# A change to a kernel

A Trainium2 kernel in raw Bass. Each change is traced through the code before it is run; then its result is given, and at the end why.

## The inputs

From the reference program:

~~~python
D_MODEL = 1024
BATCH = 1
SEQ = 512
DEPTH = 1
DEC_BATCH = 8
DEC_SEQ = 8
PAST_LEN = 1024
PAGE_SIZE = 128
HEAD_DIM = 64
ATTN_HEADS = 8
DILATED_GROUPS = ((128, 1), (512, 4), (2048, 16))
N_GROUPS = 3
ATTN_WIDTH = ATTN_HEADS * HEAD_DIM
RWKV_HEADS = 8
RWKV_WIDTH = RWKV_HEADS * HEAD_DIM
DECAY_LORA = 64
ICLR_LORA = 64
GATE_LORA = 128
D_FF = 2816
Q_BLOCK = 128
RMS_EPS = 1e-6
LN_X_EPS = 64e-5
ATTN_COLS = N_GROUPS * 3 * ATTN_WIDTH
SHIFT_SPLITS = (RWKV_WIDTH, 2 * RWKV_WIDTH, 3 * RWKV_WIDTH, 3 * RWKV_WIDTH + DECAY_LORA, 3 * RWKV_WIDTH + DECAY_LORA + ICLR_LORA)
SHIFT_COLS = 3 * RWKV_WIDTH + DECAY_LORA + ICLR_LORA + GATE_LORA
GATE_COLS = 2 * D_MODEL
IN_COLS = ATTN_COLS + SHIFT_COLS + GATE_COLS
kernel_name = 'hybrid_dilated_rwkv7_decoder_step'
~~~

The reference program's inputs, by name, type and shape:

~~~text
x_prompt: float32 [1, 512, 1024]
x_sample: float32 [8, 8, 1024]
cache_kv_w128: float32 [1, 8, 128, 2, 8, 64]
cache_kv_w512: float32 [1, 8, 512, 2, 8, 64]
cache_kv_w2048: float32 [1, 8, 1024, 2, 8, 64]
state_wkv: float32 [1, 8, 8, 64, 64]
state_shift: float32 [1, 8, 1792]
ffn1_norm: float32 [1, 1024]
ffn1_w_gate: float32 [1, 1024, 2816]
ffn1_w_up: float32 [1, 1024, 2816]
ffn1_w_down: float32 [1, 2816, 1024]
mix_norm: float32 [1, 1024]
w_in: float32 [1, 1024, 8448]
attn_q_norm: float32 [1, 3, 64]
attn_k_norm: float32 [1, 3, 64]
rwkv_mu: float32 [1, 1792]
rwkv_w0: float32 [1, 512]
rwkv_w_lora_up: float32 [1, 64, 512]
rwkv_a0: float32 [1, 512]
rwkv_a_lora_up: float32 [1, 64, 512]
rwkv_g_lora_up: float32 [1, 128, 512]
rwkv_k_k: float32 [1, 512]
rwkv_k_a: float32 [1, 512]
rwkv_r_k: float32 [1, 8, 64]
rwkv_ln_gain: float32 [1, 512]
rwkv_ln_bias: float32 [1, 512]
w_branch_attn: float32 [1, 512, 1024]
w_branch_rwkv: float32 [1, 512, 1024]
w_out: float32 [1, 1024, 1024]
ffn2_norm: float32 [1, 1024]
ffn2_w_gate: float32 [1, 1024, 2816]
ffn2_w_up: float32 [1, 1024, 2816]
ffn2_w_down: float32 [1, 2816, 1024]
~~~

## The kernel

This version passes the check below. Parts that the changes do not touch are left out, as marked.

~~~python
from contextlib import ExitStack
import numpy as np
import concourse.bass as bass
from concourse import mybir
F32 = mybir.dt.float32
F32R = mybir.dt.float32r
ALU = mybir.AluOpType
ACT = mybir.ActivationFunctionType
AX = mybir.AxisListType
D, FF = 1024, 2816
SEQ, DB, DS = 512, 8, 8
NS = DB * DS
NT = SEQ + NS
# ... lines 14 to 17 left out
CT = 4
# ... lines 19 to 23 left out
C0 = float(np.exp(-0.5))
# ... lines 25 to 28 left out
KOFF = (0, 320, 832)
NKEY = 1344
W8, W11 = KD * 128, HALF * 128
P_FFN1, P_RW, P_CT, P_ATT, P_MRG, P_OUT, P_FFN2 = 0, 30, 31, 45, 63, 67, 71
N_PAIR = 101
COLS = {}
_n = 0
for _name, _w in (("g1", 8), ("gm", 8), ("g2", 8), ("mu", 14), ("w0", 4), ("a0", 4), ("kk", 4), ("ka", 4), ("rk", 4),
                  ("lng", 4), ("lnb", 4), ("qg", 3), ("kg", 3), ("slp", 8), ("sls", 4), ("eps", 3), ("lnc", 4)):
    COLS[_name] = _n
    _n += _w
NPAR = _n
KCOL = {}
# ... lines 42 to 48 stand in the diff
CFIRST = 3 * 128
XL = KD // 2
PIECE = (15, 18, 16)
N_PIECE = 8 + 28 + 64
QKV_ORDER = ((0, 0), (1, 2), (2, 2), (1, 0), (2, 0), (0, 1), (1, 1), (2, 1), (0, 2))
AHEAD = 5
NORMS = (0, 3, 5, 4, 6, 7)
FILL = {"norm": 9, "tokens": (11, 1, 1, 0), "bonus": 2, "products": 3, "level": (3, 2, 2, 2, 2), "mv": 3, "xk": 2,
        "chunk": (1, 1, 1, 1, 1, 1, 1, 1), "tail": (3, 2)}
RW_UNITS = [("lora", 0, 0), ("lora", 0, 1)] + [("mix", 0, n) for n in range(3)]
for _ct in range(CT):
    RW_UNITS += [("gate", _ct, n) for n in range(3)] + [("mix", _ct + 1, n) for n in range(3) if _ct + 1 < CT] + [("gate", _ct, 3)]
LEVELS = ("m4", "m8", "m16", "m32", "m64")
NMASK = 512 + NKEY
def constants():
    c = np.zeros((128, NCONST), np.float32)
    def put(name, a):
        o, w = KCOL[name]
        c[:a.shape[0], o:o + w] = a
    def both(m):
        return np.concatenate([m[:64, :64], m[64:, 64:]])
    r = np.arange(128)
    t, s = r[:, None], r[None, :]
    put("ident", np.eye(128))
    put("ones", np.ones((128, 128)))
    put("bones", (t // 64 == s // 64))
    for b in (2, 4, 8, 16, 32, 64):
        m = (t // b == s // b) & (t % b >= b // 2) & (s % b < b // 2)
        put("m%d" % b, both(m))
        if b == 2:
            put("m2T", both(m.T))
    put("id2", (t % 64 == s[:, :64]))
    put("SU", both((t // CH == s // CH) & (t < s)))
    put("IU", (t // CH == s // CH) & (t <= s))
# ... lines 83 to 89 stand in the diff
    put("reset", np.broadcast_to(reset, (128, NT)))
    m = np.zeros((128, NMASK), np.float32)
    def negdist(dist, ok):
        return np.where(ok, -dist, NEG)
    res, sub = np.arange(128)[:, None] // 32, np.arange(128)[:, None] % 32
    key = np.arange(32)[None, :]
    for e in range(4):
        for g in (1, 2):
            d = 4 * (32 * e + sub - key)
            o = 256 - 64 * (e + 1) + 32 * (g - 1)
            m[:, o:o + 32] = negdist(d, (d >= 0) & (d % GROUPS[g][1] == 0) & (d <= GROUPS[g][0]))
    key = np.arange(128)[None, :]
    for o, back in ((256, 0), (384, 128)):
        d = back + 4 * sub + res - key
        m[:, o:o + 128] = negdist(d, (d >= 0) & (d <= 128))
    row = np.arange(128)
    b, tt = (row // 16)[:, None], (row % 8)[:, None]
    o = 512
    for g in range(3):
# ... lines 109 to 111 left out
        kb, kt = (np.arange(64) // 8)[None, :], (np.arange(64) % 8)[None, :]
# ... lines 113 to 115 left out
def sample_positions(g):
    p = np.arange(PASTS[g])
    return p if g < 2 else p[p % 16 < DS]
class Own:
    def __init__(self, eng, sem):
        self.eng, self.sem, self.base, self.k = eng, sem, 0, 0
    def __call__(self, ins):
        ins.then_inc(self.sem, 1)
# ... lines 124 to 126 left out
        self.saved, self.per = self.base + self.k, per
# ... lines 128 to 131 left out
class Drained:
    def __init__(self, eng):
        self.eng = eng
    def __call__(self, ins):
        self.eng.drain()
def build(nc, t):
    ctx = ExitStack()
    sems = {}
    def sem(name):
        if name not in sems:
            sems[name] = ctx.enter_context(nc.semaphore(name))
        return sems[name]
    def sb(c, name, shape, dt=F32):
        return c.enter_context(nc.sbuf_tensor(name, shape, dt))
    with ctx:
# ... lines 147 to 152 left out
        ps = ctx.enter_context(nc.psum_tensor("ps", [128, 8, 512], F32))
# ... lines 154 to 157 left out
        def K(name, rows=128):
            o, w = KCOL[name]
            return con[0:rows, o:o + w]
# ... lines 161 to 176 left out
        QKV = sb(ctx, "qkv", [128, 3, 3, NT])
        early = QKV[:, :, :, :].rearrange("p g k n -> p (g k n)")
        with ExitStack() as c:
            LR, LM, ZZ, XX, XT = ([sb(c, "%s%d" % (n, h), [128, 512]) for h in range(2)]
                                  for n in ("lraw", "lmask", "zz", "xx", "xt"))
            PR = [sb(c, "praw%d" % i, [128, NT]) for i in range(2)]
            UR, UK = sb(c, "u_r", [128, NT]), sb(c, "u_k", [128, NT])
            UW, UG = sb(c, "u_wa", [128, NT]), sb(c, "u_g", [128, NT])
            SW, AA, CC, CX = (sb(c, n, [128, NT]) for n in ("sw", "aa", "cum", "cumx"))
            EP, EM, TT = (sb(c, n, [128, NT]) for n in ("exp_p", "exp_m", "tmp"))
            FM = early[:, 0:5 * NT].rearrange("p (a n) -> p a n", a=5)
            KA, BH, KH, RH, UV = (FM[:, i] for i in range(5))
            TOK = sb(c, "tok", [128, 4, 4, 128])
# ... lines 190 to 195 left out
            SV, SVP = sb(c, "sv", [128, CT, 5, NS]), sb(c, "svp", [128, CT, DB])
            SH, SH0 = sb(c, "sh", [128, SHT, 9]), sb(c, "sh0", [128, SHT, DB])
            GL = sb(c, "gl", [128, 512])
        with ExitStack() as c:
# ... lines 200 to 202 left out
            VT, VR = sb(c, "vtok", [128, 4, 128]), sb(c, "vres", [128, 2, 4, 128])
            QP = sb(c, "qperm", [128, SEQ])
            VS = sb(c, "vsam", [64, 3, 128])
            PB = sb(c, "probs", [128, 2, 2, 512])
# ... lines 207 to 209 left out
            SPT = sb(c, "spt", [128, 12, 128])
            MSK, MSC = sb(c, "amask", [128, NMASK]), sb(c, "amask_scaled", [128, 2, 512])
            QB = sb(c, "qblk", [128, 3, DB, 32])
            QA = sb(c, "qall", [128, 3, 128])
            KV = [sb(c, "kv%d" % i, [128, 1152]) for i in range(DB)]
            OS = sb(c, "osam", [128, 256])
            ON = work[:, :, :].rearrange("p a n -> p (a n)")[:, 1792:2304].rearrange("p (n d) -> p n d", n=4)
# ... lines 217 to 222 left out
        SUU = flat(W1)[0:64]
        TOS = [a[0:64, 0:512] for a in (CC, CX, EM, EP)]
        SPREAD = [[a[0:64, 0:512] for a in p] for p in ((UR, UK), (PR[0], PR[1]))]
        SXK, SU0 = XK[:, 0:256], SW[:, 0:256]
        SST = TOK[:, :, :, :].rearrange("p a t n -> p a (t n)")
# ... lines 228 to 234 left out
        def load_unit(sp, P, par_, src, words):
            if not (isinstance(P, int) and P == 0):
                sp.wait_ge(lo_done, 2 * P - 1 + par_)
            sp.dma_start(w_raw[par_][:, 0:words], src).then_inc(loaded[par_], 16)
# ... lines 239 to 252 left out
        def unit_slice(par_, a_hi, a_lo, kw, k, nk, b):
            wk = slice(kw * 128, (kw + 1) * 128)
# ... lines 255 to 271 left out
        def rsqrt_act(own, src, ry, i):
            eps, n = ROOT[i]
            own(nc.scalar.activation(two(ry), src, ACT.Ln, bias=P1("eps", eps), scale=1.0 / n))
            nc.scalar.activation(ry, ry, ACT.Exp, scale=-0.5, bias=P1("lnc", i)).then_inc(sem("rsqrt_guess"), 1)
            own.eng.drain()
        def rsqrt_dve(own, dve, count, src, ry, rt, i):
# ... lines 278 to 280 left out
            nc.vector.scalar_tensor_tensor(two(rt), src, n * (RMS_EPS, KK_EPS, LN_EPS)[eps], two(rt), ALU.add, ALU.mult)\
# ... lines 282 to 291 left out
        NRT = (nrt_first[:, :], nrt[:, :], GI[0][:, 1, :])
        ACC = (None, nrt_first, mA)
        def add_square(dve, m, k):
            dve.wait_ge(sem("sq_ready"), 8 * m + k + 1)
            nc.vector.tensor_tensor(ACC[m][:, :], ACC[m][:, :], SQ[m][k % 2][:, :], ALU.add).then_inc(sem("sq_added"), 1)
            dve.drain()
        def sum_all(pe, m):
            pe.wait_ge(sem("sq_added"), 7 * m)
            for c in range(2):
                last = nc.tensor.matmul(ps[:, 4 + c, 0:HC], K("ones"), ACC[m][:, c * HC:(c + 1) * HC], start=True, stop=True)
            last.then_inc(sem("sq_summed"), 8)
        def square(act, m, k, q):
            out = SQ[m][q]
            if m:
                if k == 0:
                    out = ACC[m]
                elif k >= 3:
                    act.wait_ge(sem("sq_added"), 7 * (m - 1) + k - 2)
            elif k >= 2:
# ... lines 311 to 313 left out
        def sum_squares(pe, m, k, q, start=False, stop=False):
            pe.wait_ge(sem("sq_ready"), 8 * m + k + 1)
            for c in range(2):
                last = nc.tensor.matmul(ps[:, 4 + c, 0:HC], K("ones"), SQ[m][q][:, c * HC:(c + 1) * HC], start=start, stop=stop)
# ... lines 318 to 540 left out
        def rows_of(h):
            return slice(64 * h, 64 * h + 64)
        def tile_of(a, T, h):
            return a[64 * h:64 * h + 64, T * 128:(T + 1) * 128]
        def rwkv_pe(pe):
# ... lines 546 to 551 left out
            def fill(slices):
                nonlocal filled
                for _ in range(slices):
                    i, k = 5 + filled // KD, filled % KD
                    if i == len(RW_UNITS):
                        return
                    P, q = P_RW + i // 2, i % 2
                    if k == 0:
                        unit_wait(pe, P, q)
                    last = unit_slice(q, h_hi, h_lo, k, k, KD, 2 * q)
                    if k == KD - 1:
                        last.then_inc(unit_done, 1)
                    filled += 1
            for cc in range(2):
                for c2 in range(2):
# ... lines 567 to 688 left out
                    for h in range(2):
                        for T in range(4):
                            for e in range(2):
                                last = nc.tensor.matmul(ps[rows_of(e), 7, T * 128 + 64 * h:T * 128 + 64 * h + 64],
                                                        cols(XT[h])(T, e), MV[rows_of(e), T, rows_of(h)], start=True, stop=True)
# ... lines 694 to 696 left out
                    for T in range(4):
                        for e in range(2):
                            tok = slice(64 * e, 64 * e + 64)
# ... lines 700 to 703 left out
                    for e in range(2):
                        rows = rows_of(e)
                        for T in range(4):
                            for h in range(2):
                                o = ps[rows_of(h), IN_BANK[e], 64 * T:64 * T + 64]
                                nc.tensor.matmul(o, TOK[rows, 2, T, rows_of(h)], TOK[rows, 3, T, rows_of(h)], start=(T == 0),
                                                 stop=False, skip_group_check=True)
                                last = nc.tensor.matmul(o, TOK[rows, 1, T, rows_of(h)], W1[rows, T, rows_of(h)], start=False, stop=False,
                                                        skip_group_check=True)
# ... lines 713 to 715 left out
                    for ch in range(1, NCH):
                        e, T = ch % 2, ch // 2
                        pe.wait_ge(sem("st_ready"), 1 + NCH * ct + ch)
                        nc.tensor.matmul(ps[:, IN_BANK[e], 64 * T:64 * T + 64], GG[:, e, T, :], ST[:, ch, :], start=False, stop=True,
                                         skip_group_check=True).then_inc(sem("ds_done"), 1)
                        if ch == 1:
                            for h in range(2):
                                rows = rows_of(h)
                                for k in range(4):
                                    nc.tensor.matmul(ps[rows, 5, k * 128:(k + 1) * 128], TOK[:, 3, k, rows],
                                                     LM[h][:, k * 128:(k + 1) * 128], start=(k == 0), stop=False, skip_group_check=True)
                        for h in range(2):
                            rows = rows_of(h)
                            nc.tensor.matmul(ps[rows, 5, ch * 64:ch * 64 + 64], ST[rows, ch, :], RH[rows, ch * 64:ch * 64 + 64],
                                             start=False, stop=False, skip_group_check=True)
                        if ch in (1, 3):
# ... lines 732 to 734 left out
                            for k in range(4):
                                for h in range(2):
                                    last = nc.tensor.matmul(ps[rows_of(h), 6, 64 * k:64 * k + 64], TOK[rows_of(half), 0, k, rows_of(h)],
                                                            XT[h][rows_of(half), 64 * k:64 * k + 64], start=True, stop=True)
# ... lines 739 to 742 left out
                    for h in range(2):
                        for ch in range(NCH):
                            e, T = ch % 2, ch // 2
                            last = nc.tensor.matmul(ps[64 * e:64 * e + 64, 6 + h, 64 * T:64 * T + 64],
                                                    XK[rows_of(h), 256 * e + 64 * T:256 * e + 64 * T + 64], ST[rows_of(h), ch, :], start=True, stop=True)
                        last.then_inc(sem("u_done"), 1)
                    fill(FILL["tail"][0])
                    for h in range(2):
                        rows = rows_of(h)
                        pe.wait_ge(sem("u_ready"), 2 * ct + h + 1)
                        for T in range(4):
                            last = nc.tensor.matmul(ps[rows, 5, T * 128:(T + 1) * 128], UU[:, T, rows], LR[h][:, T * 128:(T + 1) * 128],
                                                    start=False, stop=True, skip_group_check=True)
# ... lines 756 to 758 left out
        def rwkv_act(act, own):
            def take(kind, ct, n):
# ... lines 761 to 768 left out
                nc.scalar.activation(SH[:, tile, :], PR[e % 2][:, SEQ - 1:NT:DS], ACT.Copy).then_inc(sem("shift_kept"), 1)
# ... lines 770 to 790 left out
            for cc in range(2):
                for c2 in range(2):
# ... lines 793 to 818 left out
                    nc.scalar.activation(SV[:, ct], FM[:, :, SEQ:NT], ACT.Copy)
                    nc.scalar.activation(SVP[:, ct], EP[:, SEQ + DS - 1:NT:DS], ACT.Copy).then_inc(sem("sv_kept"), 1)
# ... lines 821 to 862 left out
        def rwkv_dve(dve, own):
# ... lines 864 to 868 left out
            def mix(kind, ct, n, out):
# ... lines 870 to 875 left out
                s, so = (a[:, SEQ:NT].rearrange("p (b t) -> p b t", t=DS) for a in (p, out))
                V.tensor_tensor(so[:, :, 1:DS], s[:, :, 0:DS - 1], s[:, :, 1:DS], ALU.subtract)
                own(V.tensor_tensor(so[:, :, 0], SH0[:, tile, :], s[:, :, 0], ALU.subtract))
                V.scalar_tensor_tensor(out, out, mu, p[:, :], ALU.mult, ALU.add).then_inc(sem("mixed"), 1)
# ... lines 880 to 887 left out
            for cc in range(2):
                for c2 in range(2):
# ... lines 890 to 894 left out
                    own(V.tensor_tensor_scan(CC[:, :], K("reset"), SW[:, :], 0.0, ALU.mult, ALU.add))
# ... lines 896 to 898 left out
                    own(V.scalar_tensor_tensor(UK[:, :], BH, 1.0, UK[:, :], ALU.add, ALU.mult))
# ... lines 900 to 922 left out
                    def mask(name):
                        return K(name).unsqueeze(1).to_broadcast([128, 4, 64])
                    n_d = [0, 0]
                    def evac_d(h, ins):
                        ins.then_inc(sem("mat_d%d" % h), 1)
# ... lines 928 to 932 left out
                    for h in range(2):
# ... lines 934 to 937 left out
                        V.tensor_tensor(by_tile(XX[h][:, :]), by_tile(XX[h][:, :]), mask("id2"), ALU.add)
                        my(h)
                        V.tensor_tensor(by_tile(XT[h][:, :]), by_tile(XT[h][:, :]), mask("id2"), ALU.add)
# ... lines 941 to 943 left out
                    for lv in range(5):
                        n = 2 + 3 * lv
                        if lv < 4:
# ... lines 947 to 951 left out
                            for h in range(2):
# ... lines 953 to 957 left out
                                evac_d(h, V.tensor_tensor(XX[h][:, 0:256], XX[h][:, 0:256], ps[:, 4 + (2 * n + 2 + h) % 4, 0:256], ALU.add))
                                evac_d(h, V.tensor_tensor(XT[h][:, 0:256], XT[h][:, 0:256], ps[:, 4 + (2 * n + 4 + h) % 4, 0:256], ALU.add))
                        else:
                            for h in range(2):
                                dve.wait_ge(sem("mat_done%d" % h), NPROD * ct + n + 2)
                                my(h)
                                evac_d(h, V.tensor_tensor(XT[h][:, 0:256], XT[h][:, 0:256], ps[:, 4 + (2 * n + 2 + h) % 4, 0:256], ALU.add))
                    for n, out, m in ((NPROD - 3, ZZ, "SU"), (NPROD - 2, LR, "IU"), (NPROD - 1, LM, "IU")):
                        for h in range(2):
# ... lines 967 to 970 left out
                            else:
                                a, b = (v.rearrange("p (t n) -> p t n", t=4) for v in (a, b))
                                evac_d(h, V.tensor_tensor(a, b, K(m).unsqueeze(1).to_broadcast([128, 4, 128]), ALU.mult))
# ... lines 974 to 977 left out
                    for h in range(2):
                        rows = rows_of(h)
                        ins = V.tensor_tensor(GG[rows, :, :, rows], ps[rows, 5:7, :].rearrange("p e (t n) -> p e t n", n=128)[:, :, :, rows],
                                              K("id2")[rows].unsqueeze(1).unsqueeze(1).to_broadcast([64, 2, 4, DH]), ALU.add)
                    ins.then_inc(sem("gg_evac"), 1)
# ... lines 983 to 994 left out
                    for h in range(2):
                        dve.wait_ge(sem("u_done"), 2 * ct + h + 1)
                        V.tensor_tensor(UU[:, :, rows_of(h)], ps[:, 6 + h, 0:256].rearrange("p (t n) -> p t n", n=DH),
                                        W1[:, :, rows_of(h)], ALU.add).then_inc(sem("u_ready"), 1)
# ... lines 999 to 1003 left out
        HEADS = [(ct, h) for ct in range(CT) for h in range(2)]
        def hc(ct, h):
            return slice(128 * ct + 64 * h, 128 * ct + 64 * h + 64)
        def mc(ct, h):
            return slice(256 * h + 64 * ct, 256 * h + 64 * ct + 64)
        def ahead_pe(pe, of, state):
            def fill(slices):
                if of == CT:
                    return
                for _ in range(slices):
                    n, k = state[0] // KD, state[0] % KD
                    P, q = at_unit(of, n)
                    if k == 0:
                        unit_wait(pe, P, q)
                        if of or n:
                            Pb, qb = at_unit(of, n - 1)
                            pe.wait_ge(evac[qb], Pb + 1)
                    last = unit_slice(q, h_hi, h_lo, k, k, KD, FBANK)
                    if k == KD - 1:
                        last.then_inc(unit_done, 1)
                    state[0] += 1
            return fill
        def rwsam_pe(pe, fill):
            def heads(bank, lhs, rhs, where=mc):
                for ct, h in HEADS:
                    last = nc.tensor.matmul(ps[0:64, bank, where(ct, h)], lhs(ct, h), rhs(ct, h), start=True, stop=True)
                last.then_inc(sem("smat"), 1)
            def scores(bank, a, b):
                for ct, h in HEADS:
                    last = nc.tensor.matmul(ps[0:64, bank + h, 64 * ct:64 * ct + 64], SV[rows_of(h), ct, a, :], SV[rows_of(h), ct, b, :],
# ... lines 1034 to 1037 left out
            def tm(a):
                return lambda ct, h: a[:, hc(ct, h)]
            for i, a in enumerate((0, 1, 2, 4)):
                for ct in range(CT):
                    last = nc.tensor.transpose(ps[0:64, 4 + i, 128 * ct:128 * ct + 128], SV[:, ct, a, :], K("ident"))
# ... lines 1043 to 1062 left out
            scores(4, 1, 3)
            pe.wait_ge(sem("s_dve"), 1)
            scores(6, 2, 3)
            fill(2)
            pe.wait_ge(sem("s_dve"), 2)
            heads(2, mm(SMK), tm(TOS[3]), hc)
            pe.wait_ge(sem("s_dve"), 3)
            for ct, h in HEADS:
                last = nc.tensor.matmul(ps[rows_of(h), 5, 64 * ct:64 * ct + 64], TOS[0][:, hc(ct, h)], SXT[:, mc(ct, h)],
                                        start=True, stop=True)
            last.then_inc(sem("smat"), 1)
            fill(2)
            pe.wait_ge(sem("s_act"), 4)
# ... lines 1076 to 1086 stand in the diff
            for ct in range(CT):
                last = nc.tensor.transpose(ps[0:64, 7, 128 * ct:128 * ct + 128], SU0[:, 64 * ct:64 * ct + 64], K("ident"))
            last.then_inc(sem("smat"), 1)
            fill(2)
            pe.wait_ge(sem("s_dve"), 6)
            for h in range(2):
                for ct in range(CT):
# ... lines 1094 to 1113 stand in the diff
            act.wait_ge(unit_done, units_until(P, q))
            if of:
                if n in (1, 2):
                    act.wait_ge(sem("far_v_stored"), 16 * of)
                elif n >= AHEAD:
                    act.wait_ge(sem("kv_stored"), 32 * of)
            nc.scalar.activation(two(QKV[:, g, kind, :]), bank2(bank), ACT.Copy).then_inc(evac[q], 1)
            act.drain()
        def next_hi(act, of, n):
            P, q = at_unit(of, n)
            split_hi(act, P + 1, q, W8)
        def rwsam_act(act, own):
            def take(need, out, src):
                act.wait_ge(sem("smat"), need)
                nc.scalar.activation(out, src, ACT.Copy).then_inc(sem("s_act"), 1)
                act.drain()
            nc.scalar.preload_act_table_set("natural_log_exp_and_others")
            for i in range(2):
                act.wait_ge(sem("s_tr"), i + 1)
                nc.scalar.activation(TOS[i], ps[0:64, 4 + i, :], ACT.Copy).then_inc(sem("s_tok_a"), 1)
# ... lines 1134 to 1147 left out
            nc.scalar.activation(o_rw[:, :, SEQ:NT], ps[:, 4, 0:256].rearrange("p (c n) -> p c n", c=CT), ACT.Copy)\
                .then_inc(sem("o_new"), 1)
            act.drain()
            for ct in range(CT):
# ... lines 1152 to 1155 left out
                act.dma_start(t["wkv_s"][ct], SST[:, ct, :]).then_inc(sem("wkvs_stored"), 16)
        def rwsam_dve(dve, own):
            V = nc.vector
            def by_head(a):
                return a.rearrange("p (h n) -> p h n", h=8)
            def mask(name):
                return K(name, 64)[:, 0:64].unsqueeze(1).to_broadcast([64, 8, 64])
# ... lines 1163 to 1166 left out
            def mask4(name):
                return K(name, 64)[:, 0:64].unsqueeze(1).unsqueeze(1).to_broadcast([64, 2, CT, 64])
            for i in range(2, 4):
                dve.wait_ge(sem("s_tr"), i + 1)
                V.tensor_copy(TOS[i], ps[0:64, 4 + i, :]).then_inc(sem("s_tok_d"), 1)
# ... lines 1172 to 1175 left out
            own(V.tensor_tensor(by_head(SXX), by_head(SLR), mask("m2"), ALU.mult))
            V.tensor_tensor(by_head(SXX), by_head(SXX), mask("ident"), ALU.add)
            V.tensor_tensor(by_head(SXT), by_head(SXT), mask("ident"), ALU.add)
            V.tensor_tensor(by_head(SLM), by_head(SLR), mask("m4"), ALU.mult).then_inc(sem("s_inv"), 1)
# ... lines 1180 to 1182 left out
            V.tensor_tensor(SXX, SXX, ps[0:64, 7, :], ALU.add)
            V.tensor_tensor(SXT, SXT, ps[0:64, 4, :], ALU.add)
            V.tensor_tensor(by_head(SLM), by_head(SLR), mask("m8"), ALU.mult).then_inc(sem("s_inv"), 1)
# ... lines 1186 to 1188 left out
            V.tensor_tensor(SXT, SXT, ps[0:64, 7, :], ALU.add).then_inc(sem("s_dve"), 1)
# ... lines 1190 to 1192 left out
                V.tensor_tensor(by_pair(out), score_banks(2 + 2 * i), mask4(m), ALU.mult).then_inc(sem("s_dve"), 1)
                dve.drain()
            dve.wait_ge(sem("smat"), 12)
            V.tensor_copy(SXK, ps[:, 5, 0:256]).then_inc(sem("s_dve"), 1)
            dve.drain()
            dve.wait_ge(sem("smat"), 15)
            dve.wait_ge(sem("s_act"), 5)
            V.tensor_tensor(SUU, SW1, ps[0:64, 7, :], ALU.add).then_inc(sem("s_dve"), 1)
            dve.drain()
            dve.wait_ge(sem("s_dve"), 6)
            dve.wait_ge(sem("smat"), 16)
            dve.wait_ge(sem("s_tok_d"), 2)
            dve.wait_ge(sem("o_new"), 1)
# ... lines 1206 to 1228 stand in the diff
        FO, FS, FY, FT = (EP, UR), (EM, UK), (CX, AA), TT
        def rwout_pe(pe, fill):
            def mean(ct):
                if ct == 0:
                    pe.wait_ge(sem("o_sample"), 1)
                    pe.wait_ge(sem("s_new"), CT)
                else:
                    pe.wait_ge(sem("ln_centred"), ct)
                for c in range(2):
                    last = nc.tensor.matmul(ps[:, 4 + c, 0:HC], K("bones"), o_rw[:, ct, c * HC:(c + 1) * HC], start=True, stop=True)
                last.then_inc(sem("ln_mean"), 1)
            def var(ct):
# ... lines 1241 to 1243 left out
                for c in range(2):
                    last = nc.tensor.matmul(ps[:, 6 + c, 0:HC], K("bones"), FS[ct % 2][:, c * HC:(c + 1) * HC], start=True, stop=True)
# ... lines 1246 to 1283 left out
        def rwout_dve(dve, own):
            V = nc.vector
            def centre(ct):
# ... lines 1287 to 1289 left out
                V.scalar_tensor_tensor(two(FO[ct % 2][:, :]), bank2(4), -1.0 / DH, two(o_rw[:, ct, :]), ALU.mult, ALU.add)\
# ... lines 1291 to 1293 left out
            for ct in range(CT):
# ... lines 1295 to 1298 left out
                own(V.scalar_tensor_tensor(FT[:, :], FT[:, :], P1("lnb", ct), BN[:, ct, :], ALU.add, ALU.add))
# ... lines 1300 to 1305 left out
        SBANK, TBANK, OBANK, FBANK = (4, 5), (6, 7), (2, 3), 0
        SAMPLE_BANK = (7, 2, 3)
        OUT_T, SOUT, SOUT_T = 4, 5, 6
# ... lines 1309 to 1315 left out
        def cols_of(n):
            return slice(first_col(n), 384 if n == 0 else 512)
# ... lines 1318 to 1321 left out
        def att_pe(pe):
            for hp in range(CT):
# ... lines 1324 to 1335 left out
                def norm(i):
# ... lines 1337 to 1342 left out
                    elif i:
                        pe.wait_ge(sem("rsqrt_read"), RS_ATT + 6 * hp + (0, 1, 0, 2, 3, 4)[i])
                    for c in range(2):
                        last = nc.tensor.matmul(ps[:, b + c, 0:HC], K("bones"), asq[i % 2][:, c * HC:(c + 1) * HC], start=True, stop=True)
                    last.then_inc(sem("qk_norm"), 1)
                def turn_residues():
                    pe.wait_ge(sem("v_placed"), 2 * hp + 2)
                    pe.wait_ge(sem("so_evac"), 1 + hp)
                    for pair in range(2):
                        for res in range(4):
                            last = nc.tensor.transpose(ps[:, 6 + pair, 128 * res:128 * res + 128],
                                                       VP[:, res, 128 * pair:128 * pair + 128], K("ident"))
                    last.then_inc(sem("v_tr"), 1)
                def turn_values():
# ... lines 1357 to 1359 left out
                    for T in range(4):
                        nc.tensor.transpose(ps[:, 6, 128 * T:128 * T + 128], QKV[:, 0, 2, 128 * T:128 * T + 128], K("ident"))
                    for j in range(3):
                        last = nc.tensor.transpose(ps[0:64, 7, 128 * j:128 * j + 128], QKV[:, j, 2, SEQ:NT], K("ident"))
# ... lines 1364 to 1379 left out
                if True:
                    def sample_cached(g):
                        k0 = sum(CK[:g])
                        for e in range(2):
                            for i in range(4):
                                o = slice(32 * i, 32 * i + 32)
                                last = nc.tensor.matmul(ps[o, SAMPLE_BANK[g], 0:CK[g]], QB[:, g, 2 * i + e, :],
                                                        KV[4 * e + i][:, k0:k0 + CK[g]], start=(g > 0 and e == 0), stop=(e == 1),
                                                        skip_group_check=True)
# ... lines 1389 to 1391 left out
                    def sample_long():
# ... lines 1393 to 1395 left out
                        for i in range(DB):
# ... lines 1397 to 1399 left out
                    def sample_short():
                        pe.wait_ge(sem("v_evac"), 1 + 2 * hp + 2)
                        for g in range(3):
                            nc.tensor.matmul(ps[:, SAMPLE_BANK[0], 128 + 64 * g:192 + 64 * g], QA[:, g, :], QKV[:, g, 1, SEQ:NT],
                                             start=(g == 0), stop=False, skip_group_check=True)
                        sample_cached(0)
                    def scores(n):
# ... lines 1407 to 1411 left out
                        for back in range(min(n, 1) + 1):
                            k0 = 128 * (n - back)
                            for h in range(2):
                                r, o = rows_of(h), ps[:, SBANK[h], 256 + 128 * back:384 + 128 * back]
                                nc.tensor.matmul(o, QP[r, 128 * n:128 * n + 128], QKV[r, 0, 1, k0:k0 + 128], start=True, stop=True)
                        for g in (1, 2):
                            for res in range(4):
                                for h in range(2):
                                    r = rows_of(h)
# ... lines 1421 to 1425 left out
                    def turn(n):
                        for h in range(2):
# ... lines 1428 to 1432 left out
                            src = [PB[:, n % 2, h, 256 + 128 * back:384 + 128 * back] for back in range(min(n, 1) + 1)]
                            s0 = first_col(n)
                            for pair in range(n // 2 + 1):
                                src.append(PB[:, n % 2, h, s0 + 128 * pair:s0 + 128 * pair + 128])
                            for i, a in enumerate(src):
                                last = nc.tensor.transpose(ps[:, TBANK[h], 128 * i:128 * i + 128], a, K("ident"))
                            last.then_inc(sem("block_turned"), 1)
                    def mix(n):
# ... lines 1441 to 1445 left out
                        for h in range(2):
                            pe.wait_ge(sem("pt_copied%d" % h), 4 * hp + n + 1)
                            dh = slice(64 * h, 64 * h + 64)
                            ob = ps[:, OBANK[n % 2], dh]
                            for back in range(local):
                                nc.tensor.matmul(ob, PT[h][:, back, :], VT[:, n - back, dh], start=(h == 0 and back == 0), stop=False,
                                                 skip_group_check=True)
                            for pair in range(pairs):
                                w = 64 * min(2, n + 1 - 2 * pair)
                                for res in range(4):
                                    r = slice(32 * res, 32 * res + 32)
                                    last = nc.tensor.matmul(ps[r, OBANK[n % 2], dh], PT[h][0:w, local + pair, r],
                                                            VR[0:w, pair, res, dh], start=False, stop=(pair == pairs - 1),
                                                            skip_group_check=True)
# ... lines 1460 to 1465 left out
                    turn(0)
# ... lines 1467 to 1469 left out
                    turn(1)
# ... lines 1471 to 1473 left out
                    turn(2)
                    fill(2)
                    mix(2)
                    turn(3)
                    fill(6)
                    mix(3)
                    def sample_turn(tl):
                        if tl == 2:
                            pe.wait_ge(sem("spt_copied"), 3 * hp + 1)
                        for i in range(4):
                            c, w = STILES[4 * tl + i]
                            last = nc.tensor.transpose(ps[0:w, TBANK[tl % 2], 128 * i:128 * i + 128], SB[:, c:c + w], K("ident"))
# ... lines 1486 to 1493 left out
                    for n in range(4):
                        last = nc.tensor.transpose(ps[:, OUT_T, 128 * n:128 * n + 128], ON[:, n, :], K("ident"))
# ... lines 1496 to 1498 left out
                    for i in range(DB):
                        pe.wait_ge(sem("kv_in%d" % i), 16 * (2 * hp + 2))
                    for half in range(2):
                        def out_of(i):
                            return ps[32 * i:32 * i + 16, SOUT, 128 * half:128 * half + 128]
                        def rows(i):
                            return slice(16 * (4 * half + i), 16 * (4 * half + i) + 16)
# ... lines 1506 to 1519 left out
                    for e in range(2):
                        last = nc.tensor.transpose(ps[:, SOUT_T, 128 * e:128 * e + 128], OS[:, 128 * e:128 * e + 128], K("ident"))
# ... lines 1522 to 1524 left out
        def att_act(act):
            own = Drained(act)
            nc.scalar.preload_act_table_set("natural_log_exp_and_others")
            for hp in range(CT):
# ... lines 1529 to 1582 left out
                def sample_turned(tl):
# ... lines 1584 to 1586 left out
                    ins = nc.scalar.activation(SPT[:, 4 * tl:4 * tl + full, :].rearrange("p k n -> p (k n)"), ps[:, b, 0:128 * full], ACT.Copy)
                    if full == 1:
                        ins = nc.scalar.activation(SPT[0:64, 9:12, :].rearrange("p k n -> p (k n)"), ps[0:64, b, 128:512], ACT.Copy)
                    ins.then_inc(sem("spt_copied"), 1)
# ... lines 1591 to 1615 left out
        def att_dve(dve):
# ... lines 1617 to 1622 left out
            for hp in range(CT):
                if True:
# ... lines 1625 to 1638 left out
                    def v_out(g):
                        dve.wait_ge(sem("v_tr"), 2 * hp + (1 if g == 2 else 2))
                        if g == 2:
                            for pair in range(2):
                                ins = V.tensor_copy(VR[:, pair].rearrange("p r n -> p (r n)"), ps[:, 6 + pair, :])
                        else:
                            V.tensor_copy(VT[:, :, :].rearrange("p t n -> p (t n)"), ps[:, 6, :])
                            ins = V.tensor_copy(VS[:, :, :].rearrange("p g n -> p (g n)"), ps[0:64, 7, 0:384])
                        ins.then_inc(sem("v_evac"), 1)
# ... lines 1648 to 1652 left out
                    def spread():
                        for h in range(2):
                            r = rows_of(h)
                            src = QKV[r, :, 0, SEQ:NT].rearrange("p g (b t) -> p g b t", t=DS)
                            for e in range(2):
                                V.tensor_copy(QB[r, :, e:DB:2, 16 * e + 8 * h:16 * e + 8 * h + 8], src[:, :, e:DB:2, :])
                            ins = V.tensor_copy(QA[r, :, :].rearrange("p g (b n) -> p g b n", n=16)[:, :, :, 8 * h:8 * h + 8], src)
                        ins.then_inc(sem("q_spread"), 1)
# ... lines 1661 to 1677 left out
                    def biased(n):
# ... lines 1679 to 1682 left out
                        for h in range(2):
                            c = cols_of(n)
                            ins = V.tensor_tensor_reduce(PB[:, n % 2, h, c], ps[:, SBANK[h], c], MSC[:, h, c], -1.0, 3.0e38,
                                                         ALU.add, ALU.min, nmx[:, n % 2, h:h + 1])
                        ins.then_inc(sem("block_biased"), 1)
# ... lines 1688 to 1701 left out
                    def scaled(n):
                        dve.wait_ge(sem("block_mixed"), 4 * hp + n + 1)
                        for h in range(2):
                            ins = V.tensor_scalar(ON[:, n, 64 * h:64 * h + 64], ps[:, OBANK[n % 2], 64 * h:64 * h + 64],
                                                  rsum[:, n % 2, h:h + 1], None, ALU.mult)
                        ins.then_inc(sem("block_scaled"), 1)
# ... lines 1708 to 1739 left out
                    for e in range(4):
                        r = slice(32 * e, 32 * e + 16)
                        ins = V.tensor_copy(OS[r, :], ps[r, SOUT, 0:256])
                    ins.then_inc(sem("os_ready"), 1)
                    dve.wait_ge(sem("os_tr"), hp + 1)
                    for h in range(2):
                        r = rows_of(h)
                        ins = V.tensor_copy(o_at[r, hp, SEQ:NT].rearrange("p (b t) -> p b t", t=DS),
                                            ps[r, SOUT_T, 0:256].rearrange("p (b n) -> p b n", n=32)[:, :, 8 * h:8 * h + 8])
                    ins.then_inc(sem("so_evac"), 1)
# ... lines 1750 to 1758 left out
        def merge_act(act):
            for k in range(8):
                src = o_at[:, k, :] if k < 4 else o_rw[:, k - 4, :]
                nc.scalar.activation(o_hi[:, k, :], src, ACT.Copy).then_inc(sem("o_hi_ready"), 1)
# ... lines 1763 to 1775 left out
        def merge_dve(dve, own):
            V = nc.vector
            for k in range(8):
                src = o_at[:, k, :] if k < 4 else o_rw[:, k - 4, :]
                dve.wait_ge(sem("o_hi_ready"), k + 1)
                V.tensor_tensor(o_lo[:, k, :], src, o_hi[:, k, :].bitcast(F32), ALU.subtract).then_inc(sem("o_split"), 1)
                dve.drain()
            with dve.Fori(0, 4) as jj:
                own.enter(jj, 2)
                for q in range(2):
# ... lines 1786 to 1793 left out
                    V.tensor_tensor(mA[:, :], mA[:, :], sR[:, :], ALU.add).then_inc(sem("mrg_ready"), 1)
# ... lines 1795 to 1801 left out
            for k in range(KD):
                q, P = k % 2, P_OUT + k // 2
                dve.wait_ge(unit_done, 2 * P + q + 1)
                V.tensor_tensor(two(x[:, k, :]), two(x[:, k, :]), bank2(2 * q), ALU.add).then_inc(evac[q], 1)
# ... lines 1806 to 1822 left out
        def _(pe):
            begin(pe, "pe")
            pe.drain().then_inc(sem("vc_used"), DB)
# ... lines 1826 to 1899 left out
        def _(sp):
# ... lines 1901 to 1925 left out
            sp.dma_start(SST, t["state"]).then_inc(sem("s_states"), 16)
# ... lines 1927 to 2002 left out
    for kind, ct, n in RW_UNITS:
# ... lines 2004 to 2064 left out
~~~

## The check

Each version is built for the chip and then run in the instruction-level simulator with its race detector on. The run must end, and the outputs must be finite and agree with the reference within bounds. A version can fail by a data race, a semaphore race, a deadlock, NaN or inf, wrong values, a read of memory that it has not written, or a refusal by the build. The simulator fills memory that was never written with NaN and refuses most reads of bytes that still belong to an earlier tile.

## Change 1, to the kernel above

~~~diff
--- before.py
+++ after.py
@@ -42,7 +42,7 @@
 _n = 0
 for _name, _w in (("ident", 128), ("ones", 128), ("bones", 128), ("m2T", 64), ("m2", 64), ("m4", 64), ("m8", 64),
                   ("m16", 64), ("m32", 64), ("m64", 64), ("SU", 64), ("IU", 128), ("SU8", 64), ("IU8", 64),
-                  ("seq", 8), ("id2", 64), ("reset", NT)):
+                  ("seq", 4), ("id2", 64), ("reset", NT)):
     KCOL[_name] = (_n, _w)
     _n += _w
 NCONST = _n
@@ -83,7 +83,7 @@
     t, s = t[:64], s[:, :64]
     put("SU8", (t // DS == s // DS) & (t < s))
     put("IU8", (t // DS == s // DS) & (t <= s))
-    put("seq", (np.arange(64)[:, None] // DS == np.arange(8)[None, :]))
+    put("seq", (np.arange(64)[:, None] % 32 // DS == np.arange(4)[None, :]))
     reset = np.ones(NT)
     reset[0:SEQ:CH] = 0
     reset[SEQ::DS] = 0
@@ -1076,11 +1076,10 @@
             heads(4, mm(SXT), tm(SMV), hc)
             pe.wait_ge(sem("s_dve"), 5)
             pe.wait_ge(sem("s_states"), 16)
-            for ct, h in HEADS:
-                for b in range(DB):
-                    c = slice(64 * ct + 8 * b, 64 * ct + 8 * b + 8)
-                    last = nc.tensor.matmul(ps[rows_of(h), 6, c], SST[rows_of(h), ct, 64 * b:64 * b + 64], SXK[rows_of(h), c],
-                                            start=True, stop=True)
+            for ct, b, h in ((ct, b, h) for ct in range(CT) for b in range(DB) for h in range(2)):
+                c = slice(64 * ct + 8 * b, 64 * ct + 8 * b + 8)
+                last = nc.tensor.matmul(ps[rows_of(h), 6, c], SST[rows_of(h), ct, 64 * b:64 * b + 64], SXK[rows_of(h), c],
+                                        start=True, stop=True)
             last.then_inc(sem("smat"), 1)
             fill(2)
             pe.wait_ge(sem("s_act"), 6)
@@ -1094,20 +1093,28 @@
                     o = ps[rows_of(h), 4, 64 * ct:64 * ct + 64]
                     nc.tensor.matmul(o, SUU[:, hc(ct, h)], SNB[:, mc(ct, h)], start=(ct == 0), stop=False, skip_group_check=True)
                     nc.tensor.matmul(o, TOS[3][:, hc(ct, h)], SNK[:, mc(ct, h)], start=False, stop=True, skip_group_check=True)
-                    for b in range(DB):
-                        c = slice(64 * ct + 8 * b, 64 * ct + 8 * b + 8)
-                        last = nc.tensor.matmul(ps[rows_of(h), 3, c], SST[rows_of(h), ct, 64 * b:64 * b + 64],
-                                                SV[rows_of(h), ct, 3, 8 * b:8 * b + 8], start=True, stop=True)
+            for ct, b, h in ((ct, b, h) for ct in range(CT) for b in range(DB) for h in range(2)):
+                c = slice(64 * ct + 8 * b, 64 * ct + 8 * b + 8)
+                last = nc.tensor.matmul(ps[rows_of(h), 3, c], SST[rows_of(h), ct, 64 * b:64 * b + 64],
+                                        SV[rows_of(h), ct, 3, 8 * b:8 * b + 8], start=True, stop=True)
             last.then_inc(sem("smat"), 1)
-            for ct, h in HEADS:
-                pe.wait_ge(sem("s_spread"), 2 * ct + h + 1)
-                if ct >= 2:
+            for ct in range(CT):
+                pe.wait_ge(sem("s_spread"), ct + 1)
+                if ct == 1:
+                    pe.wait_ge(sem("o_new"), 1)
+                    pe.wait_ge(sem("o_sample"), 1)
+                elif ct >= 2:
                     pe.wait_ge(sem("s_new"), ct - 1)
-                o = ps[rows_of(h), 5 + ct % 2, :]
-                nc.tensor.matmul(o, TOS[1][:, hc(ct, h)], SPREAD[h][0], start=True, stop=False)
-                nc.tensor.matmul(o, TOS[2][:, hc(ct, h)], SPREAD[h][1], start=False, stop=True).then_inc(sem("s_dstate"), 1)
-                if h:
-                    fill(2)
+                for turn in range(2):
+                    for a in range(2):
+                        for h in range(2):
+                            q = h ^ turn
+                            toks = slice(32 * q, 32 * q + 32)
+                            last = nc.tensor.matmul(ps[rows_of(h), (6, 4)[ct % 2] + q, 0:256], TOS[1 + a][toks, hc(ct, h)],
+                                                    SPREAD[ct % 2][a][toks, 256 * h:256 * h + 256],
+                                                    start=(a == 0), stop=(a == 1), skip_group_check=True)
+                last.then_inc(sem("s_dstate"), 1)
+                fill(2)
         def raw_out(act, of, n, bank):
             P, q = at_unit(of, n)
             g, kind = QKV_ORDER[n]
@@ -1206,23 +1213,26 @@
             V.tensor_tensor(o_rw[:, :, SEQ:NT], o_rw[:, :, SEQ:NT], ps[:, 3, 0:256].rearrange("p (c n) -> p c n", c=CT), ALU.add)\
                 .then_inc(sem("o_sample"), 1)
             dve.drain()
-            seq = K("seq", 64).unsqueeze(2).to_broadcast([64, 8, 64])
+            seq = K("seq", 64).unsqueeze(1).unsqueeze(3).to_broadcast([64, 2, 4, 64])
+            def by_sample(a):
+                return a.rearrange("p (h b n) -> p h b n", h=2, b=4)
             for ct in range(CT):
-                for h in range(2):
-                    if ct:
-                        dve.wait_ge(sem("s_dstate"), 2 * ct + h - 1)
-                    for a, src in ((0, SUU), (1, TOS[3])):
-                        ins = V.tensor_tensor(by_head(SPREAD[h][a]), src[:, hc(ct, h)].unsqueeze(1).to_broadcast([64, 8, 64]),
-                                              seq, ALU.mult)
-                    ins.then_inc(sem("s_spread"), 1)
-                    dve.drain()
+                if ct >= 2:
+                    dve.wait_ge(sem("s_dstate"), ct - 1)
+                for a, src in ((0, SUU), (1, TOS[3])):
+                    both = src[:, 128 * ct:128 * ct + 128].rearrange("p (h n) -> p h n", h=2)
+                    ins = V.tensor_tensor(by_sample(SPREAD[ct % 2][a]), both.unsqueeze(2).to_broadcast([64, 2, 4, 64]), seq, ALU.mult)
+                ins.then_inc(sem("s_spread"), 1)
+                dve.drain()
                 if ct:
                     new_state(dve, own, ct - 1)
             new_state(dve, own, CT - 1)
         def new_state(dve, own, ct):
             V = nc.vector
-            dve.wait_ge(sem("s_dstate"), 2 * ct + 2)
-            own(V.tensor_tensor(SST[:, ct, :], SST[:, ct, :], ps[:, 5 + ct % 2, :], ALU.add))
+            dve.wait_ge(sem("s_dstate"), ct + 1)
+            def two_of(a):
+                return a.rearrange("p (q n) -> p q n", q=2)
+            own(V.tensor_tensor(two_of(SST[:, ct, :]), two_of(SST[:, ct, :]), ps[:, (6, 4)[ct % 2]:(6, 4)[ct % 2] + 2, 0:256], ALU.add))
             s3 = SST[:, ct, :].rearrange("p (b n) -> p b n", b=DB)
             V.tensor_tensor(s3, s3, SVP[:, ct, :].unsqueeze(2).to_broadcast([128, DB, DH]), ALU.mult).then_inc(sem("s_new"), 1)
             dve.drain()
~~~

### Trace

1. Hunks in order.
- Constant table: "seq" narrows from 8 to 4 columns, so `id2` and `reset` move down 4 fp32 columns and NCONST shrinks by 4.
- `constants()`: the values of "seq" become (p % 32) // 8 == b for b in 0..3.
- PE, first state product: loop order becomes ct, b, h; bank 6, SST, SXK, `smat`.
- PE, second state product: taken out of the bank 4 loop, order ct, b, h; bank 3, `smat`.
- PE, state update: `s_spread` waits ct+1, new waits on `o_new` and `o_sample`, K=32 matmuls into banks 6,7 or 4,5, `s_dstate` once per ct.
- DVE, spread: SPREAD indexed by ct%2, one pair of operations per ct, `s_dstate` and `s_spread` recounted.
- DVE, `new_state`: waits ct+1, reads two half banks.

2. Constants. `%` and `//` bind left to right, so p=37 gives 5 // 8 = 0 and p=63 gives 31 // 8 = 3. `put` stores 64 rows by 4 columns, matching width 4. Every other field is looked up through KCOL, so the 16-byte shift follows by name.

3. Spread shapes. `K("seq", 64)` is [64,4]; `unsqueeze(1).unsqueeze(3)` makes [64,1,4,1], broadcast to [64,2,4,64]. `both` is [64,2,64], with `unsqueeze(2)` [64,2,1,64]. `by_sample` splits 512 into 2, 4, 64. Are three free dimensions acceptable to this instruction? The `GG` evacuation already uses `tensor_tensor` on [64,2,4,DH] with a broadcast operand, and `mask4` is [64,2,CT,64]. All operands start at partition 0, so the two-quadrant hang condition is absent.

4. Values of the update. Token p belongs to sample p // 8 = 4q + (p % 32) // 8, with q = p // 32. For head h, the matmul takes rows 32q..32q+31 and columns 256h..256h+255, so column block b accumulates exactly the tokens of sample 4q+b. The result goes to `ps[rows_of(h), base+q, 0:256]`. `new_state` reads [128,2,256] from banks base and base+1 and adds it to SST split as q then 256, i.e. sample 4q+b at column 64(4q+b). The layouts agree. Pairing also holds: a=0 gives TOS[1] with the SUU spread, a=1 gives TOS[2] with the TOS[3] spread, as in the removed lines. `src[:, 128*ct:128*ct+128]` split by h equals `hc(ct, h)`.

5. Accumulation flags. Per ct the issue order is turn 0: a0 (h0,q0), a0 (h1,q1), a1 (h0,q0), a1 (h1,q1); turn 1: the same with q swapped. `start=(a == 0)` clears one bank over the quadrants written. For base 6 the groups are bank 6 partitions 0-63, bank 7 partitions 64-127, then bank 7 partitions 0-63 and bank 6 partitions 64-127. No two groups share a bank and quadrant, so no start wipes another sum.

6. Do row tiles collide? Row tile 0 (q=0) always writes bank base, and row tile 32 (q=1) always writes base+1. The Trainium skill's PSUM page raises a collision for different row tiles of one tiling mode in one bank × quadrant; here they never even share a bank. Lhs and rhs start on the same partition, 0 or 32, and outputs start at 0 or 64, which are legal tile positions. A 32-row by 64-column tile has no printed twin, though 64 by 32 tiles appear in `mix`; its build-time acceptance rests on the 32-strip rule.

7. The two reordered products. h=0 and h=1 now alternate, with row tiles 0 and 64 in the same bank (6 or 3). They write partitions 0-63 and 64-127, disjoint quadrants, which the measured rule allows; the quoted vendor guide is stricter, forbidding different row tiles one bank at once. The passing RWKV loop issues the same arrangement: `ps[rows, 5, ch * 64...]` from `ST[rows, ch, :]` for h=0 then h=1. Each small matmul has start and stop, so order does not change values. The last one carries the single `smat`; the Trainium skill's TensorE page states that MATMULs complete in program order. Totals of `smat` stay the same. The bank 4 chain is unaffected by moving bank 3 work out of it: start at ct=0 per h, later ct columns overwrite on clear bits.

8. Bank ownership at ct=0. Banks 6,7 were last used by the first product and the SU0 transposes. PE waited `s_act` 6 before transposing SU0, and `s_dve` 6 follows the DVE read of bank 7 into SUU. The ACT line reading bank 6 is left out; SU0 as operand of the transposes fits that wait. At ct=1, bank 4 was read by ACT under `o_new`, and the new `pe.wait_ge(sem("o_new"), 1)` covers it; bank 5 was read into SXK, covered by the earlier `s_dve` 5 wait. At ct=2 banks 6,7 need `s_new` 1, at ct=3 banks 4,5 need `s_new` 2: both come after the PSUM read in `new_state`. Fills write FBANK 0, elsewhere.

9. Semaphore run. DVE: spread 0 → `s_spread` 1, spread 1 → 2 with no wait (other buffers), `new_state(0)` waits `s_dstate` 1 → `s_new` 1. ct=2 waits `s_dstate` 1, meaning UR and UK were consumed, then `s_spread` 3, `new_state(1)` waits 2. ct=3 waits 2, `s_spread` 4, `new_state(2)` waits 3, `new_state(3)` waits 4. PE: ct=0 needs 1; ct=1 needs 2, `o_new`, `o_sample`, all raised before DVE needs `s_dstate` 2; ct=2 needs `s_spread` 3 and `s_new` 1; ct=3 needs 4 and 2. Does a cycle exist? None: every wait points to an earlier trip. The totals, 4 and 4, match all printed waits.

10. SPREAD reuse and SST. UR,UK serve even ct, PR odd. PE still reading ct=1's PR is protected at ct=3 by `s_dstate` 2. SST is read by the bank 3 product before `new_state` writes it; DVE waited `smat` 16. After the section, `rwout_pe` waits `s_new` CT before writing banks 4,5. Left-out ACT lines might name `s_dstate` or `s_spread`; nothing printed does.

11. Weighing. No printed line produces a race, cycle or wrong layout. The riskiest new access is the write of bank 4 at ct=1, closed by the `o_new` wait; next is the alternating row tiles in one bank, closed by disjoint quadrants. The remaining doubt is acceptance of the 32 by 64 tile and unseen users of the recounted semaphores. The forecast is a pass.

Verdict before the run: it passes the check (chance of passing: 84 in 100).

### Result

The version passed the check. It also gave the right result on a Trainium2 chip.

## Why change 1 passed

A near version failed with a data race:

~~~text
PsumBankConflict: PSUM bank conflict (core 0): PE WRITE(ps) and the earlier PE WRITE(ps) both use PSUM bank 5, partitions 0-31, and nothing orders them: the earlier instruction is PE instruction #6917 and engine PE is only synchronized with PE instructions through #6914. PSUM collision: two Tensor Engine matmuls from different row tiles (stationary operands at SBUF partitions 0 and 32, tiling mode 32x64) write the same PSUM bank quadrant (partitions 0-63 and 0-63) without ordering. The PE array runs different row tiles of one tiling mode concurrently; on trn2 this is NRT error 1004 (PSUM_COLLISION) at 4 or more fp32 columns per matmul and silently wrong sums at 1-2 columns.
[cut]
~~~

From that version to this one:

~~~diff
--- before.py
+++ after.py
@@ -1101,5 +1101,8 @@
             for ct in range(CT):
                 pe.wait_ge(sem("s_spread"), ct + 1)
-                if ct >= 2:
+                if ct == 1:
+                    pe.wait_ge(sem("o_new"), 1)
+                    pe.wait_ge(sem("o_sample"), 1)
+                elif ct >= 2:
                     pe.wait_ge(sem("s_new"), ct - 1)
                 for turn in range(2):
@@ -1108,5 +1111,5 @@
                             q = h ^ turn
                             toks = slice(32 * q, 32 * q + 32)
-                            last = nc.tensor.matmul(ps[rows_of(h), 5 + ct % 2, 256 * q:256 * q + 256], TOS[1 + a][toks, hc(ct, h)],
+                            last = nc.tensor.matmul(ps[rows_of(h), (6, 4)[ct % 2] + q, 0:256], TOS[1 + a][toks, hc(ct, h)],
                                                     SPREAD[ct % 2][a][toks, 256 * h:256 * h + 256],
                                                     start=(a == 0), stop=(a == 1), skip_group_check=True)
@@ -1228,5 +1231,7 @@
             V = nc.vector
             dve.wait_ge(sem("s_dstate"), ct + 1)
-            own(V.tensor_tensor(SST[:, ct, :], SST[:, ct, :], ps[:, 5 + ct % 2, :], ALU.add))
+            def two_of(a):
+                return a.rearrange("p (q n) -> p q n", q=2)
+            own(V.tensor_tensor(two_of(SST[:, ct, :]), two_of(SST[:, ct, :]), ps[:, (6, 4)[ct % 2]:(6, 4)[ct % 2] + 2, 0:256], ALU.add))
             s3 = SST[:, ct, :].rearrange("p (b n) -> p b n", b=DB)
             V.tensor_tensor(s3, s3, SVP[:, ct, :].unsqueeze(2).to_broadcast([128, DB, DH]), ALU.mult).then_inc(sem("s_new"), 1)
~~~

The riskiest place is the split of each state update into K=32 matmuls. `toks = slice(32 * q, 32 * q + 32)` makes q the row tile, and the two row tiles run concurrently in the array. The rule is on the PSUM skill page and in the message: two row tiles of one tiling mode may not write one bank and quadrant unordered.

The near version wrote `ps[rows_of(h), 5 + ct % 2, 256 * q:256 * q + 256]`, so for one head both q shared a bank and partitions, differing only in columns. Its message names that: bank 5, stationary operands at partitions 0 and 32, mode 32x64, partitions 0-63 for both. Bank 5 is ct=0 or ct=2; the pair is likely a turn 0 write with q=0 and a turn 1 write with q=1, both h=0. Turn order was no ordering.

Here `(6, 4)[ct % 2] + q` ties the bank to q: q=0 writes 6 or 4, q=1 writes 7 or 5. `new_state` reads the pair as [128, 2, 256], keeping sample 4q+b at column 64(4q+b). Since bank 4 held sums that ACT copies under `o_new`, the wait on `o_new` at ct=1 orders its reuse; bank 5's earlier SXK read is ordered by `s_dve` 5.

The trace in hindsight. The forecast was right. Step 6 decided it: row tile 0 always writes the base bank, row tile 32 the next one.

One sentence of step 9 is too broad: not every wait points to an earlier trip, since PE's wait for `s_spread` ct + 1 is met by the spread of the same ct. Its conclusion holds, because DVE raises that count before it waits for PE's `s_dstate` of that ct. 

Step 8 rests on the left-out ACT line that reads bank 6, and step 10 on left-out users of the recounted semaphores; the pass settles both for the simulator. Step 6's doubt about 32 by 64 tiles is settled for the build, and the chip's right result settles it there. Step 7's alternating row tiles 0 and 64 in banks 6 and 3 stay in disjoint quadrants; the run on the chip also came out right.

To carry over. When a matmul's contraction is cut into row tiles of 32 partitions, check that no two row tiles write one PSUM bank and quadrant unordered, even at disjoint columns; then check who last read each newly used bank.
